# A change to a kernel

A Trainium2 kernel in Tile for eight cores. Each change is traced through the code before it is run; then its result is given, and at the end why.

## The inputs

From the reference program:

~~~python
D_MODEL = 1024
BATCH = 1
SEQ = 512
DEPTH = 2
N_MEM = 256
CONV_CH = D_MODEL // 2
CONV_WIDTH = 31
DIFF_HEADS = 4
DIFF_HEAD_DIM = 64
DIFF_V_DIM = 2 * DIFF_HEAD_DIM
DIFF_QK = DIFF_HEADS * 2 * DIFF_HEAD_DIM
DIFF_WIDTH = DIFF_HEADS * DIFF_V_DIM
IN_COLS = 2 * CONV_CH + 2 * DIFF_QK + DIFF_WIDTH
Q_BLOCK = 128
REL_BUCKETS = 32
REL_MAX_DIST = 128
RWKV_HEAD_DIM = 64
RWKV_HEADS = D_MODEL // RWKV_HEAD_DIM
DECAY_LORA = 64
ICLR_LORA = 64
GATE_LORA = 160
GN_EPS = 64e-5
XATTN_HEADS = 4
XATTN_HEAD_DIM = D_MODEL // XATTN_HEADS
FFN_HIDDEN = 4 * D_MODEL
N_EVEN = (DEPTH + 1) // 2
N_ODD = DEPTH // 2
NORM_EPS = 1e-6
kernel_name = 'hybrid_conv_diffattn_rwkv7_encoder'
~~~

## The kernel

This version passes the check below. Parts that the changes do not touch are left out, as marked.

~~~python
import math
from contextlib import ExitStack
import numpy as np
import concourse.bass as bass
from concourse import mybir
from concourse.kernels.custom_comms import mesh
ALL = ("core_a", "core_b", "hbm")
HEAD = ("core_a", "core_b")
RG = [list(range(8))]
BF = mybir.dt.bfloat16
F16 = mybir.dt.float16
F32 = mybir.dt.float32
ACT = mybir.ActivationFunctionType
OP = mybir.AluOpType
AX = mybir.AxisListType
DBG = None
H3X = False
def input_shard_spec():
    return {
        "rel_bias_table": (None, HEAD),
        "conv_w": (None, None, ALL),
        "conv_b": (None, ALL),
        "rwkv_w_r": (None, None, ALL),
# ... lines 24 to 33 stand in the diff
        "rwkv_k_a": (None, ALL),
        "rwkv_r_k": (None, ALL, None),
        "rwkv_ln_g": (None, ALL),
        "rwkv_ln_b": (None, ALL),
        **({"h3x": (None, None, None, ALL)} if H3X else {}),
        "ffn_w_up": (None, None, ALL),
        "ffn_w_down": (None, ALL, None),
    }
def _buckets():
    rel = np.arange(-511, 512)
    n = np.abs(rel)
    nf = np.maximum(n, 1).astype(np.float32)
    large = 8 + (np.log(nf / np.float32(8)) / np.float32(math.log(16.0)) * np.float32(8)).astype(np.int32)
    large = np.minimum(large, 15)
    b = np.where(rel > 0, 16, 0) + np.where(n < 8, n, large)
    oh = np.zeros((32, 1024), np.float32)
    oh[b, np.arange(1023)] = 1.0
    return oh
def kernel(tc, ins, outs):
    nc = tc.nc
    V, S, G, T, SP = nc.vector, nc.scalar, nc.gpsimd, nc.tensor, nc.sync
    CH = 32
    RS = 1.0 / 16
    NCH = 512 // CH
    oh_d = nc.inline_tensor(_buckets(), name="relpos_onehot")
# ... lines 59 to 66 stand in the diff
    def dbg(name, ap):
        if DBG is None:
            return
        d = nc.dram_tensor("dbg_" + name, list(ap.shape), ap.dtype)
        SP.dma_start(out=d[:], in_=ap)
        DBG.append("dbg_" + name)
    def after(dma, inst):
        if inst is not None:
            tc.add_manual_dep(
                dma.ins,
                inst.ins.name,
                mybir.DependencyInfo(mybir.DependencyClass.Sync, mybir.DependencyReason.DATA),
                reason="pace weight load",
            )
    with (
        tc.sbuf_pool(name="const", bufs=1) as cp,
        tc.sbuf_pool(name="wt", bufs=1) as wp,
# ... lines 84 to 86 left out
    ):
        st = ExitStack()
        l0 = st.enter_context(tc.sbuf_pool(name="l0", bufs=1))
        S.preload_act_table_set("natural_log_exp_and_others")
        pid = SP.partition_id()
        def ps(dtype=F32, name="mm"):
            return pp.tile([128, 512 if dtype == F32 else 1024], dtype, name=name, tag="mm")
        xf = wp.tile([128, 4, 1024], BF, name="xf", tag="u8", bufs=3)
        xv = ins["x"][0].rearrange("(t p) d -> p t d", p=128)
        for t in range(4):
            (SP if t % 2 == 0 else S).dma_start(out=xf[:, t, :], in_=xv[:, t, :])
        bank = cp.tile([128, 128], BF, name="bank")
        V.memset(bank[:], 0.0)
        SP.dma_start(out=bank[0:16, :], in_=ins["norm_mix"].rearrange("l (k p) -> (l k) p", p=128))
        SP.dma_start(out=bank[16:32, :], in_=ins["norm_xattn"].rearrange("l (k p) -> (l k) p", p=128))
        SP.dma_start(out=bank[32:48, :], in_=ins["norm_mem"].rearrange("l (k p) -> (l k) p", p=128))
        SP.dma_start(out=bank[48:64, :], in_=ins["norm_ffn"].rearrange("l (k p) -> (l k) p", p=128))
        SP.dma_start(out=bank[64:72, :], in_=ins["norm_final"].rearrange("(k p) -> k p", p=128))
        SP.dma_start(out=bank[72:120, :], in_=ins["rwkv_mu"].rearrange("o m (k p) -> (o m k) p", p=128))
        win = l0.tile([128, 8, 6, 64], BF, name="win", tag="win")
        w_in = ins["ab_w_in"][0]
        for g in range(4):
            SP.dma_start(
                out=win[:, :, g, :],
                in_=w_in[:, 0:2048].rearrange("(k p) (g c) -> p k g c", p=128, g=4)[:, :, g, bass.ds(pid * 64, 64)],
            )
        xt = l0.tile([64, 1024], BF, name="xt", tag="t2", bufs=2)
        SP.dma_start(out=xt[:], in_=ins["x"][0, bass.ds(pid * 64, 64), :])
        SP.dma_start(
            out=win[:, :, 4:6, :].rearrange("p k a c -> p k (a c)"),
            in_=w_in[:, 2048:2560].rearrange("(k p) (h c) -> p k h c", p=128, c=128)[:, :, bass.ds(pid // 2, 1), :],
        )
        bank2 = cp.tile([128, 128], BF, name="bank2")
        V.memset(bank2[:], 0.0)
        S.dma_start(out=bank2[0:2, :], in_=ins["rwkv_w0"][0])
        S.dma_start(out=bank2[2:4, :], in_=ins["rwkv_a0"][0])
        S.dma_start(out=bank2[4:5, :], in_=ins["rwkv_k_k"][:])
        S.dma_start(out=bank2[5:6, :], in_=ins["rwkv_k_a"][:])
        S.dma_start(out=bank2[6:7, :], in_=ins["rwkv_r_k"].rearrange("o h n -> o (h n)"))
        S.dma_start(out=bank2[7:8, :], in_=ins["rwkv_ln_g"][:])
        S.dma_start(out=bank2[8:9, :], in_=ins["rwkv_ln_b"][:])
        S.dma_start(out=bank2[9:10, :], in_=ins["diff_subln_g"][:])
        cw = ins["conv_w"][0]
        S.dma_start(out=bank2[10:25, :].rearrange("j (two c) -> j two c", two=2), in_=cw[0:30, :].rearrange("(j two) c -> j two c", two=2))
        S.dma_start(out=bank2[25:26, 0:64], in_=cw[30:31, :])
        S.dma_start(out=bank2[26:34, 0:64], in_=ins["conv_ln_g"].rearrange("o (r c) -> (o r) c", c=64))
        S.dma_start(out=bank2[34:42, 0:64], in_=ins["conv_ln_b"].rearrange("o (r c) -> (o r) c", c=64))
        S.dma_start(out=bank2[42:43, 0:64], in_=ins["conv_b"][:])
        S.dma_start(out=bank2[43:44, 0:64], in_=ins["diff_lq1"][:])
        S.dma_start(out=bank2[43:44, 64:128], in_=ins["diff_lq2"][:])
        S.dma_start(out=bank2[44:45, 0:64], in_=ins["diff_lk1"][:])
        S.dma_start(out=bank2[44:45, 64:128], in_=ins["diff_lk2"][:])
        ident = cp.tile([128, 128], BF, name="ident")
        G.memset(ident[:], 1.0)
        G.affine_select(out=ident[:], in_=ident[:], pattern=[[-1, 128]], compare_op=OP.is_equal, fill=0.0, base=0, channel_multiplier=1)
        identh = cp.tile([128, 128], F16, name="identh")
        V.tensor_copy(identh[:], ident[:])
        i64 = cp.tile([128, 128], F16, name="i64")
        V.tensor_scalar(out=i64[:], in0=ident[:], scalar1=64.0, scalar2=None, op0=OP.mult)
        flip = cp.tile([128, 128], BF, name="flip")
        G.memset(flip[:], 1.0)
        G.affine_select(out=flip[:], in_=flip[:], pattern=[[1, 128]], compare_op=OP.is_equal, fill=0.0, base=-127, channel_multiplier=1)
        ohs = l0.tile([32, 1024], BF, name="ohs", tag="t2", bufs=2)
        G.dma_start(out=ohs[:], in_=oh_d[:])
        masks = cp.tile([128, 4, 128], BF, name="masks")
        G.dma_start(out=masks[:], in_=msk_d.rearrange("p (m c) -> p m c", m=4))
        ones = cp.tile([128, 128], BF, name="ones")
        V.memset(ones[:], 1.0)
        bones = cp.tile([128, 128], BF, name="bones")
        V.memset(bones[:], 0.0)
        V.memset(bones[0:64, 0:64], 1.0)
# ... lines 158 to 165 stand in the diff
        V.memset(cst[:, 0:1], 1e-6)
        V.memset(cst[:, 1:2], 1e-5)
        V.memset(cst[:, 2:3], 64e-5 * RS * RS)
        eps6, eps5, epsg = cst[:, 0:1], cst[:, 1:2], cst[:, 2:3]
        gv = cp.tile([128, 128], F32, name="gv")
        gv2 = cp.tile([128, 64], F32, name="gv2")
        t0 = ps(BF)
        T.transpose(t0[:, 0:128], bank[:], ident[:])
        V.tensor_copy(gv[:], t0[:, 0:128])
        t0 = ps(BF)
        T.transpose(t0[:, 0:128], bank2[:], ident[:])
        V.tensor_copy(gv2[:], t0[:, 0:64])
        def rms(h, goff, name, split=False):
            sq = tp.tile([128, 8, 64], BF, name="sq")
            S.activation(sq[:], h[:], ACT.Square)
            hg = tp.tile([128, 8, 64], F32, name="hg")
            V.tensor_tensor(out=hg[:], in0=h[:], in1=gv[:, goff : goff + 8].unsqueeze(2).to_broadcast([128, 8, 64]), op=OP.mult)
# ... lines 183 to 186 left out
            S.activation(rs[:], ss[:, 0:64], ACT.Ln, scale=1.0 / 1024, bias=eps6)
            S.activation(rs[:], rs[:], ACT.Exp, scale=-0.5)
            hn = tp.tile([128, 8, 64], F16, name="hn")
            rb_ = rs[:].unsqueeze(1).to_broadcast([128, 8, 64])
# ... lines 191 to 195 left out
        def split_hl(f):
            hi = tp.tile([128, 8, 64], F16, name="hi")
            S.copy(hi[:], f[:])
            lo = tp.tile([128, 8, 64], F16, name="lo")
            V.tensor_tensor(out=lo[:], in0=f[:], in1=hi[:], op=OP.subtract)
            return hi, lo
        def gather_h(hn, name):
            hall = ap_.tile([128, 8, 512], F16, name="hall", tag="hall")
            mesh.tile_mesh_allgather_device(tc, hall[:], hn[:].rearrange("p k t -> p (k t)"), "R p f -> S p R f", replica_groups=RG)
            return hall[:].rearrange("p r (k t) -> p r k t", k=8)
        def load_big(src, name, inst):
            w = wp.tile([128, 8, 1024], BF, name=name, tag="wbig", bufs=3)
            sv = src.rearrange("(k p) c -> p k c", p=128)
            for q in range(2):
                after(SP.dma_start(out=w[:, 4 * q : 4 * q + 4, :], in_=sv[:, 4 * q : 4 * q + 4, :]), inst)
            return w
        def big(w, *acts):
            o = ps()
            n = 8 * len(acts)
            for d in range(8):
                for i, (a, k) in enumerate((a, k) for a in acts for k in range(8)):
                    T.matmul(o[:, d * 64 : d * 64 + 64], w[:, k, d * 128 : d * 128 + 128], a[:, k, :], start=(i == 0), stop=(i == n - 1))
            return o
        XT = wp.tile([128, 8, 512], BF, name="XT", tag="u8", bufs=3)
        for t in range(4):
            t0 = ps(BF)
            for k in range(8):
                T.transpose(t0[:, k * 128 : k * 128 + 128], xf[:, t, k * 128 : k * 128 + 128], ident[:])
            (S.copy if t % 2 else V.tensor_copy)(XT[:, :, t * 128 : t * 128 + 128], t0[:].rearrange("p (k t) -> p k t", k=8))
        xsq = wp.tile([128, 8, 512], BF, name="xsq", tag="u8", bufs=3)
        for k in range(8):
            if k % 2:
                S.activation(xsq[:, k, :], XT[:, k, :], ACT.Square)
            else:
                V.tensor_tensor(out=xsq[:, k, :], in0=XT[:, k, :], in1=XT[:, k, :], op=OP.mult)
        t0 = ps()
# ... lines 232 to 234 left out
        S.activation(R0[:], t0[:], ACT.Ln, scale=1.0 / 1024, bias=eps6)
        S.activation(R0[:], R0[:], ACT.Exp, scale=-0.5)
        hres = ap_.tile([128, 8, 64], F32, name="hres", tag="hres", bufs=2)
        t0 = ps(BF)
        for k in range(8):
            T.transpose(t0[:, k * 64 : k * 64 + 64], xt[:, k * 128 : k * 128 + 128], ident[0:64, 0:64])
# ... lines 241 to 261 left out
        S.dma_start(out=tabT[:], in_=ins["rel_bias_table"][:])
# ... lines 263 to 267 left out
        S.dma_start(out=fdram[:], in_=fsb[:])
        strip = l0.tile([128, 896], BF, name="strip")
        fap = bass.AP(fdram, 0, [[1, 128], [1, 896]])
        S.dma_start(out=strip[:], in_=fap)
# ... lines 272 to 274 left out
        V.tensor_tensor(out=lp[0:64, 0:1], in0=gv2[0:64, 43:44], in1=gv2[0:64, 44:45], op=OP.mult)
        V.tensor_tensor(out=lp[64:128, 1:2], in0=gv2[64:128, 43:44], in1=gv2[64:128, 44:45], op=OP.mult)
        t0 = ps()
# ... lines 278 to 281 left out
        V.tensor_tensor(out=nlam[:], in0=le[:, 1:2], in1=le[:, 0:1], op=OP.subtract)
        V.tensor_scalar(out=nlam[:], in0=nlam[:], scalar1=-lam_init, scalar2=None, op0=OP.add)
        subg = cp.tile([128, 1], F32, name="subg")
        V.tensor_scalar(out=subg[:], in0=gv2[:, 9:10], scalar1=1.0 - lam_init, scalar2=None, op0=OP.mult)
# ... lines 286 to 294 left out
        V.tensor_tensor(out=ug[:], in0=pu[:], in1=R0[:], op=OP.mult)
        sg = l0.tile([64, 512], F32, name="sg", tag="f2", bufs=3)
        S.activation(sg[:], ug[64:128, :], ACT.Exp, scale=-1.0)
        V.tensor_scalar(out=sg[:], in0=sg[:], scalar1=1e18, scalar2=None, op0=OP.min)
# ... lines 299 to 302 left out
        V.tensor_tensor(out=up[0:64, 15:527], in0=ug[0:64, :], in1=sg[:], op=OP.mult)
        V.tensor_tensor(out=up[64:128, 14:526], in0=ug[0:64, :], in1=sg[:], op=OP.mult)
# ... lines 305 to 307 left out
        V.scalar_tensor_tensor(out=qT[:], in0=pqk[0:64, :], scalar=0.125, in1=R0[0:64, :], op0=OP.mult, op1=OP.mult)
        last0 = V.tensor_tensor(out=kT[:], in0=pqk[64:128, :], in1=R0[64:128, :], op=OP.mult)
# ... lines 310 to 318 left out
        V.tensor_tensor(out=vf[:], in0=pv[:], in1=R0[:], op=OP.mult)
        t0 = ps(F16)
# ... lines 321 to 353 left out
        t0 = ps()
# ... lines 355 to 357 left out
        V.tensor_scalar(out=cmu[:], in0=t0[0:64, 0:64], scalar1=-1.0 / 512, scalar2=None, op0=OP.mult)
        xc = l0.tile([64, 8, 64], F32, name="xc", tag="f2", bufs=3)
        V.tensor_tensor(out=xc[:], in0=crx[:], in1=cmu[:].unsqueeze(1).to_broadcast([64, 8, 64]), op=OP.add)
        xq = l0.tile([64, 8, 64], BF, name="xq", bufs=1)
        S.activation(xq[:], xc[:], ACT.Square)
        t0 = ps()
# ... lines 364 to 368 left out
        V.tensor_tensor(out=xc[:], in0=xc[:], in1=crs[:].unsqueeze(1).to_broadcast([64, 8, 64]), op=OP.mult)
        V.tensor_tensor(out=xc[:], in0=xc[:], in1=gv2[0:64, 26:34].unsqueeze(2).to_broadcast([64, 8, 64]), op=OP.mult)
        V.tensor_tensor(out=xc[:], in0=xc[:], in1=gv2[0:64, 34:42].unsqueeze(2).to_broadcast([64, 8, 64]), op=OP.add)
        xs = l0.tile([64, 8, 64], F32, name="xs", tag="f2", bufs=3)
        S.activation(xs[:], xc[:], ACT.Exp, scale=-1.0)
        V.tensor_scalar(out=xs[:], in0=xs[:], scalar1=1e18, scalar2=None, op0=OP.min)
# ... lines 375 to 384 left out
        after(SP.dma_start(out=memt[:], in_=ins["mem"][0].rearrange("(j p) d -> p j d", p=128)), last0)
# ... lines 386 to 437 left out
        V.scalar_tensor_tensor(out=dv[:], in0=ov[:, :, 1, :], scalar=nlam[:], in1=ov[:, :, 0, :], op0=OP.mult, op1=OP.add)
        dq = l0.tile([128, 256], BF, name="dq", bufs=1)
        S.activation(dq[:], dv[:].rearrange("p h t -> p (h t)"), ACT.Square)
        t0 = ps()
# ... lines 442 to 462 left out
        def xattn(l, h, wq, wo):
            hi, lo = rms(h, 16 + 8 * l, f"xn{l}", split=True)
# ... lines 465 to 481 left out
            for s in range(2):
                S.activation(p_[:, 256 * s : 256 * s + 256], s_[:, 256 * s : 256 * s + 256], ACT.Exp, bias=mx[:, s : s + 1], accum_out=sm[:, s : s + 1])
# ... lines 484 to 486 left out
            for s in range(2):
                V.tensor_scalar(out=p_[:, 256 * s : 256 * s + 256], in0=p_[:, 256 * s : 256 * s + 256], scalar1=sm[:, s : s + 1], scalar2=None, op0=OP.mult)
                for j in range(2):
                    T.transpose(tt[:, (2 * s + j) * 128 : (2 * s + j) * 128 + 128], p_[:, 256 * s + 128 * j : 256 * s + 128 * j + 128], identh[:])
# ... lines 491 to 504 left out
            S.copy(ox[:].rearrange("p k t -> p (k t)"), po[:])
            return residual(big(wo, ox), h)
        def ffn(l, h):
            hn = rms(h, 48 + 8 * l, f"fn{l}")
            HN = gather_h(hn, f"agf{l}")
# ... lines 510 to 513 left out
            for m in range(4):
                o = ps()
                for k in range(8):
                    T.matmul(o[:], wup[l][:, k, m * 128 : m * 128 + 128], HN[:, :, k, :], start=(k == 0), stop=(k == 7))
                rl = fp.tile([128, 512], F32, name="rl", bufs=2)
                S.activation(rl[:], o[:], ACT.Relu, scale=0.125)
                V.tensor_tensor(out=hid[:, m, :], in0=rl[:], in1=rl[:], op=OP.mult)
            fs = fp.tile([128, 8, 8, 64], F16, name="fs")
            for d in range(8):
# ... lines 523 to 525 left out
                ev = S.copy if d % 2 else V.tensor_copy
                first = ev(fs[:, :, d, :], o[:].rearrange("p (s t) -> p s t", s=8))
            fr = fp.tile([128, 8, 512], F16, name="fr")
            mesh.tile_mesh_alltoall_device(tc, fr[:], fs[:].rearrange("p s d t -> p s (d t)"), replica_groups=RG)
# ... lines 530 to 543 left out
        if "h3x" in ins:
# ... lines 545 to 547 left out
            for q in range(3):
                SP.dma_start(out=h3b[:], in_=ins["h3x"][q])
                if q == 0:
                    V.tensor_copy(h3[:], h3b[:])
                else:
                    V.tensor_tensor(out=h3[:], in0=h3[:], in1=h3b[:], op=OP.add)
        wr_ = ins["rwkv_w_r"][0], ins["rwkv_w_k"][0], ins["rwkv_w_v"][0]
        wraw = wp.tile([128, 8, 484], BF, name="wraw", tag="u8", bufs=3)
# ... lines 556 to 582 stand in the diff
        sr = ExitStack()
# ... lines 584 to 651 stand in the diff
        G.memset(smask[:], 1.0)
        G.memset(smask[:, 0, :].rearrange("p (c t) -> p c t", t=CH)[:, :, 0:1], 0.0)
        G.memset(smask[:, 1, :].rearrange("p (c t) -> p c t", t=CH)[:, :, CH - 1 : CH], 0.0)
        hal2 = ap_.tile([128, 8, 512], F16, name="hall", tag="hall")
        AR = hal2[:, 0:4, :].rearrange("p (z r) (q a t) -> p z (r q) a t", z=2, q=2, a=2)
        Bf = rp_.tile([128, 2, 512], F16, name="Bf")
        Kf = rp_.tile([128, 2, 512], F16, name="Kf")
        kd = rp_.tile([128, 2, 512], F16, name="kd")
        wtot = rp_.tile([128, 2, NCH], F32, name="wtot")
        Btok = hal2[:, 4:6, :].rearrange("p z (q t) -> p z q t", q=4)
# ... lines 662 to 670 stand in the diff
            V.tensor_scalar(out=L[:], in0=L[:], scalar1=dc, scalar2=dc, op0=OP.mult, op1=OP.add)
            A = rp_.tile([128, 512], F32, name="A", tag="f512", bufs=5)
            S.activation(A[:], pa[:], ACT.Tanh, scale=0.5, bias=nw0[:, 2 + z : 3 + z])
            V.tensor_scalar(out=A[:], in0=A[:], scalar1=0.5, scalar2=0.5, op0=OP.mult, op1=OP.add)
            c = rp_.tile([128, 512], F32, name="c", tag="f512", bufs=5)
            if z == 0:
                V.tensor_tensor_scan(out=c[:], data0=smask[:, 0, :], data1=L[:], initial=0.0, op0=OP.mult, op1=OP.add)
            else:
                V.tensor_tensor_scan(out=c[:, ::-1], data0=smask[:, 1, ::-1], data1=L[:, ::-1], initial=0.0, op0=OP.mult, op1=OP.add)
            cmid = rp_.tile([128, NCH], F32, name="cmid", tag="cmid", bufs=2)
            cv = c[:].rearrange("p (n t) -> p n t", t=CH)
# ... lines 682 to 688 stand in the diff
            S.activation(Ep[:], c[:], ACT.Exp)
            En = rp_.tile([128, 512], F16, name="En", tag="b512", bufs=5)
            S.activation(En[:], c[:], ACT.Exp, scale=-1.0)
            e = CH - 1 if z == 0 else 0
            wt_ = rp_.tile([128, NCH], F32, name="wt_", tag="wt_", bufs=2)
            V.tensor_copy(wt_[:], cv[:, :, e : e + 1].rearrange("p n t -> p (n t)"))
            if z == 0:
                V.tensor_tensor(out=wt_[:, 0 : NCH - 1], in0=wt_[:, 0 : NCH - 1], in1=cmid[:, 1:NCH], op=OP.add)
# ... lines 697 to 709 stand in the diff
                T.transpose(t0[:, t * 128 : t * 128 + 128], Bf[:, z, t * 128 : t * 128 + 128], identh[:])
                T.transpose(t0[:, 512 + t * 128 : 640 + t * 128], Kf[:, z, t * 128 : t * 128 + 128], identh[:])
            S.copy(Btok[:, z].rearrange("p t c -> p (t c)"), t0[:, 0:512])
# ... lines 713 to 792 stand in the diff
        Pb = rp_.tile([128, 2, NCH, 64], F16, name="Pb")
        for z in range(2):
            pq = ps()
            for h in range(2):
                hs = slice(h * 64, h * 64 + 64)
# ... lines 798 to 807 stand in the diff
            for rg in range(4):
                o = ps()
                for h in range(2):
                    hs = slice(h * 64, h * 64 + 64)
                    rs_ = slice(rg * 32, rg * 32 + 32)
                    for z in range(2):
                        for t in range(4):
                            col = (z * 4 + t) * 64
                            pr_ = prods(z, h, t, rs_, hs)
                            for i_, (l_, r_) in enumerate(pr_):
                                T.matmul(o[hs, col : col + 64], l_, r_, start=(i_ == 0), stop=(i_ == len(pr_) - 1), tile_position=(rg * 32, h * 64))
                banks.append(o[:].rearrange("p (z t j) -> p z t j", z=2, t=4))
            return banks
        for rg, o in enumerate(chunk_mm("P", lambda z, h, t, rs_, hs: [(RB[z, h][rs_, t, 0:64], Btok[rs_, z, t, hs])])):
            V.tensor_tensor(
                out=Pb[:].rearrange("p z (t r) j -> p z t r j", r=4)[:, :, :, rg, :],
                in0=o,
# ... lines 825 to 832 stand in the diff
            V.tensor_tensor(
                out=Zw[:].rearrange("p z (t r) j -> p z t r j", r=4)[:, :, :, rg, :],
                in0=o,
                in1=wtot[:].rearrange("p z (t r) -> p z t r", r=4)[:, :, :, rg].unsqueeze(3).to_broadcast([128, 2, 4, 64]),
                op=OP.mult,
            )
        for i in range(NCH):
            for z in range(2):
                cn = i if z == 0 else NCH - 1 - i
                nx = cn + 1 if z == 0 else cn - 1
                if i == 0:
                    V.tensor_copy(Sb[:, z, nx, :], Zw[:, z, cn, :])
                    continue
                if i < NCH - 1:
                    pst = ps()
                    for h in range(2):
                        hs = slice(h * 64, h * 64 + 64)
                        T.matmul(pst[hs, 0:64], Pb[hs, z, cn, :], Sb[hs, z, cn, :], start=True, stop=True)
                    V.scalar_tensor_tensor(
                        out=Sb[:, z, nx, :], in0=pst[:, 0:64], scalar=wtot[:, z, cn : cn + 1], in1=Zw[:, z, cn, :], op0=OP.mult, op1=OP.add
                    )
                for h in range(2):
                    hs = slice(h * 64, h * 64 + 64)
                    T.matmul(py[hs, cn * CH : cn * CH + CH], Sb[hs, z, cn, :], Qb[hs, z, cn * CH : cn * CH + CH], start=False, stop=False)
# ... lines 857 to 877 stand in the diff
        yrx = rp_.tile([128, 8, 64], F16, name="yrx")
        mesh.tile_mesh_alltoall_device(tc, yrx[:], ysend[:], replica_groups=RG)
        h4 = residual(big(w_o, yrx), h3)
        sr.close()
        dbg("h4", h4[:])
        h5 = xattn(1, h4, wq1, wo1)
        dbg("h5", h5[:])
        h6, _ = ffn(1, h5)
        dbg("h6", h6[:])
        hn = rms(h6, 64, "fin")
        t0 = ps(F16)
        for k in range(8):
            T.transpose(t0[0:64, k * 128 : k * 128 + 128], hn[:, k, :], identh[:])
        fo = ap_.tile([64, 1024], BF, name="fo")
        V.tensor_copy(fo[:], t0[0:64, :])
        fin = wp.tile([64, 8, 1024], BF, name="fin", tag="wbig", bufs=3)
        mesh.tile_mesh_allgather_device(tc, fin[:], fo[:], "R p f -> S p R f", replica_groups=RG)
        SP.dma_start(out=outs[0].rearrange("o (r p) f -> p (o r) f", p=64), in_=fin[:])
~~~

## The check

Each version is built for the chip and then run in the instruction-level simulator with its race detector on. The run must end, and the outputs must be finite and agree with the reference within bounds. A version can fail by a data race, a semaphore race, a deadlock, NaN or inf, wrong values, a read of memory that it has not written, or a refusal by the build. The simulator fills memory that was never written with NaN and refuses most reads of bytes that still belong to an earlier tile. Tile gives a tile its slot at its first write; tiles of one tag take their slots in the order in which the code first writes them, while other ready work may be reordered; a deadlock over slots is found when the kernel is built. The race detector takes semaphore waits and drains, with what follows from them, as order. Queue order serves between TensorE's matmuls and transposes, except in the row-tile case below; on another engine it does not order a compute instruction's write after an earlier compute instruction's read, whatever the distance. It also counts as data races, when nothing orders them, two engines on one PSUM bank and 32-partition quadrant, reads included; two matmuls from different row tiles of one tiling mode into one bank and quadrant; and two Pool instructions in which different Q7 cores both read or both write the same 16 partitions, the cores being counted from each operand's start partition. A wait on an engine's compute instruction covers its earlier compute instructions. Most reads of SBUF or PSUM bytes last written under another tensor's name are refused, padding included.

## Change 1, to the kernel above

~~~diff
--- before.py
+++ after.py
@@ -24,10 +24,8 @@
         "rwkv_w_k": (None, None, ALL),
         "rwkv_w_v": (None, None, ALL),
         "rwkv_w0": (None, None, ALL),
-        "rwkv_w1": (None, None, None, ALL),
         "rwkv_w2": (None, None, None, ALL),
         "rwkv_a0": (None, None, ALL),
-        "rwkv_a1": (None, None, None, ALL),
         "rwkv_a2": (None, None, None, ALL),
         "rwkv_g2": (None, None, ALL),
         "rwkv_k_k": (None, ALL),
@@ -59,8 +57,8 @@
     r_, c_ = np.arange(128)[:, None], np.arange(128)[None, :]
     same = (r_ // CH) == (c_ // CH)
     msk = np.concatenate(
-        [same & (r_ < c_), same & (r_ <= c_), same & (r_ > c_), same & (r_ >= c_)], axis=1
-    ).astype(np.float32)
+        [m.astype(np.float32) * s for m, s in ((same & (r_ < c_), -1), (same & (r_ <= c_), 1), (same & (r_ > c_), -1), (same & (r_ >= c_), 1))], axis=1
+    )
     msk_d = nc.inline_tensor(msk, name="chunk_masks")
     fdram = nc.dram_tensor("relvec", [1, 1024], BF)
     dbgn = []
@@ -158,8 +156,10 @@
         V.memset(bones[64:128, 64:128], 1.0)
         zero = cp.tile([128, 128], BF, name="zero")
         V.memset(zero[:], 0.0)
-        hident = cp.tile([128, 128], BF, name="hident")
-        V.tensor_scalar(out=hident[:], in0=ident[:], scalar1=0.5, scalar2=None, op0=OP.mult)
+        nidh = cp.tile([128, 128], F16, name="nidh")
+        V.tensor_scalar(out=nidh[:], in0=ident[:], scalar1=-1.0, scalar2=None, op0=OP.mult)
+        cent = cp.tile([128, 128], F16, name="cent")
+        V.scalar_tensor_tensor(out=cent[:], in0=bones[:], scalar=-1.0 / 64, in1=ident[:], op0=OP.mult, op1=OP.add)
         ident2 = cp.tile([128, 64], BF, name="ident2")
         V.tensor_tensor(out=ident2[:], in0=ident[:, 0:64], in1=ident[:, 64:128], op=OP.add)
         cst = cp.tile([128, 8], F32, name="cst")
@@ -556,27 +556,31 @@
         G.memset(wraw[:, :, 384:484], 0.0)
         for i in range(3):
             after(SP.dma_start(out=wraw[:, :, i * 128 : i * 128 + 128], in_=wr_[i].rearrange("(k p) c -> p k c", p=128)), last0)
-        for z in range(2):
-            after(SP.dma_start(out=wraw[:, :, 384 + 8 * z : 392 + 8 * z], in_=ins["rwkv_w1"][0, z].rearrange("(k p) c -> p k c", p=128)), last0)
-            after(SP.dma_start(out=wraw[:, :, 416 + 8 * z : 424 + 8 * z], in_=ins["rwkv_a1"][0, z].rearrange("(k p) c -> p k c", p=128)), last0)
+        for i, nm in enumerate(("rwkv_w1", "rwkv_a1")):
+            src = ins[nm][0].rearrange("z (k p) c -> p z k c", p=128)[:, bass.ds(pid // 4, 1), :, bass.ds((pid % 4) * 16, 16)]
+            after(SP.dma_start(out=wraw[:, :, 384 + 32 * i : 400 + 32 * i].unsqueeze(1), in_=src), last0)
         g1v = ins["rwkv_g1"][0].rearrange("(k p) c -> p k c", p=128)
         after(SP.dma_start(out=wraw[:, :, 448:464], in_=g1v[:, :, bass.ds(pid * 16, 16)]), last0)
         after(SP.dma_start(out=wraw[:, :, 480:484], in_=g1v[:, :, bass.ds(pid * 4 + 128, 4)]), last0)
         wB = wp.tile([128, 8, 484], F16, name="wB", tag="u8", bufs=3)
         wA = wp.tile([128, 8, 484], F16, name="wA", tag="u8", bufs=3)
-        for lo, hi, mi in ((0, 128, 0), (128, 256, 2), (256, 384, 3), (384, 416, 1), (416, 448, 4), (448, 484, 5)):
-            mu = gv[:, 72 + 8 * mi : 80 + 8 * mi].unsqueeze(2).to_broadcast([128, 8, hi - lo])
-            G.tensor_tensor(out=wB[:, :, lo:hi], in0=wraw[:, :, lo:hi], in1=mu, op=OP.mult)
-            G.tensor_tensor(out=wA[:, :, lo:hi], in0=wraw[:, :, lo:hi], in1=wB[:, :, lo:hi], op=OP.subtract)
-        lw2 = wp.tile([128, 2, 2, 128], BF, name="lw2")
-        G.memset(lw2[:], 0.0)
+        muh = cp.tile([128, 48], F32, name="muh")
+        muc = cp.tile([128, 48], F32, name="muc")
+        G.tensor_scalar(out=muh[:], in0=gv[:, 72:120], scalar1=0.5, scalar2=None, op0=OP.mult)
+        G.tensor_scalar(out=muc[:], in0=gv[:, 72:120], scalar1=-1.0, scalar2=1.0, op0=OP.mult, op1=OP.add)
+        for lo, hi, mi in ((128, 256, 2), (384, 416, 1), (416, 448, 4), (448, 484, 5), (0, 128, 0), (256, 384, 3)):
+            for w_, m_, e_ in ((wB, muh, V), (wA, muc, G)):
+                e_.tensor_tensor(
+                    out=w_[:, :, lo:hi], in0=wraw[:, :, lo:hi], in1=m_[:, 8 * mi : 8 * mi + 8].unsqueeze(2).to_broadcast([128, 8, hi - lo]), op=OP.mult
+                )
+        lw2 = wp.tile([128, 2, 128], BF, name="lw2")
         lg2 = wp.tile([128, 2, 128], BF, name="lg2")
-        for z in range(2):
-            for i, nm in enumerate(("rwkv_w2", "rwkv_a2")):
-                for r in range(8):
-                    after(SP.dma_start(out=lw2[r * 16 + z * 8 : r * 16 + z * 8 + 8, i, z, :], in_=ins[nm][0, z, r * 8 : r * 8 + 8, :]), last0)
+        G.memset(lg2[:, 1, :], 0.0)
+        for i, nm in enumerate(("rwkv_w2", "rwkv_a2")):
+            after(SP.dma_start(out=lw2[:, i, :], in_=ins[nm][0].rearrange("z r c -> (z r) c")), last0)
         after(SP.dma_start(out=lg2[:, 0, :], in_=ins["rwkv_g2"][0, 0:128, :]), last0)
-        after(SP.dma_start(out=lg2[0:32, 1, :], in_=ins["rwkv_g2"][0, 128:160, :]), last0)
+        for r in range(8):
+            after(SP.dma_start(out=lg2[16 * r : 16 * r + 4, 1, :], in_=ins["rwkv_g2"][0, 128 + 4 * r : 132 + 4 * r, :]), last0)
         w_o = load_big(ins["rwkv_w_o"][0], "w_o", last1)
         wq1 = load_big(ins["xattn_w_q"][1], "wq1", last1)
         wo1 = load_big(ins["xattn_w_o"][1], "wo1", last1)
@@ -584,68 +588,67 @@
         rp_ = sr.enter_context(tc.sbuf_pool(name="rw", bufs=1))
         hn = rms(h3, 8, "rn")
         HN = gather_h(hn, "agr")
-        def shifted(lo, m, i):
-            p1 = ps()
-            for k in range(8):
-                T.matmul(p1[0:m, :], wB[:, k, lo : lo + m], HN[:, :, k, :], start=(k == 0), stop=(k == 7))
-            sb = rp_.tile([128, 514], F16, name="shb")
-            G.memset(sb[:, 0:1], 0.0)
-            G.memset(sb[:, 513:514], 0.0)
-            S.copy(sb[0:m, 1:513], p1[0:m, :])
-            p0 = ps()
-            for k in range(8):
-                T.matmul(p0[0:m, :], wA[:, k, lo : lo + m], HN[:, :, k, :], start=(k == 0), stop=False)
-            T.matmul(p0[0:m, :], hident[0:m, 0:m], sb[0:m, 0:512], start=False, stop=False)
-            T.matmul(p0[0:m, :], hident[0:m, 0:m], sb[0:m, 2:514], start=False, stop=True)
-            return p0
-        kp = shifted(128, 128, 2)
+        hs = wp.tile([128, 8, 8, 64], F16, name="hs", tag="u8", bufs=3)
+        V.tensor_tensor(out=hs[:, 1:8, :, 0:1], in0=HN[:, 0:7, :, 63:64], in1=HN[:, 1:8, :, 1:2], op=OP.add)
+        V.tensor_copy(hs[:, 0, :, 0:1], HN[:, 0, :, 1:2])
+        V.tensor_tensor(out=hs[:, 0:7, :, 63:64], in0=HN[:, 0:7, :, 62:63], in1=HN[:, 1:8, :, 0:1], op=OP.add)
+        V.tensor_copy(hs[:, 7, :, 63:64], HN[:, 7, :, 62:63])
+        for k in range(8):
+            V.tensor_tensor(out=hs[:, :, k, 1:63], in0=HN[:, :, k, 0:62], in1=HN[:, :, k, 2:64], op=OP.add)
+        def shifted(lo, m):
+            o = ps()
+            for k in range(8):
+                T.matmul(o[0:m, :], wA[:, k, lo : lo + m], HN[:, :, k, :], start=(k == 0), stop=False)
+            for k in range(8):
+                T.matmul(o[0:m, :], wB[:, k, lo : lo + m], hs[:, :, k, :], start=False, stop=(k == 7))
+            return o
+        kp = shifted(128, 128)
+        kq = rp_.tile([128, 512], F16, name="kq", tag="b512", bufs=5)
+        S.activation(kq[:], kp[:], ACT.Square, scale=gv2[:, 4:5])
         kT_ = rp_.tile([128, 512], F16, name="kT_")
-        V.tensor_copy(kT_[:], kp[:])
+        S.copy(kT_[:], kp[:])
         kk = rp_.tile([128, 512], F32, name="kk", tag="f512", bufs=5)
         V.tensor_scalar(out=kk[:], in0=kp[:], scalar1=gv2[:, 4:5], scalar2=None, op0=OP.mult)
-        kq = rp_.tile([128, 512], F16, name="kq", tag="b512", bufs=5)
-        S.activation(kq[:], kk[:], ACT.Square)
+        pl = shifted(384, 100)
         t0 = ps()
         T.matmul(t0[:], bones[:], kq[:], start=True, stop=True)
         kr = rp_.tile([128, 512], F32, name="kr", tag="f512", bufs=5)
         V.tensor_scalar(out=kr[:], in0=t0[:], scalar1=1e-24, scalar2=None, op0=OP.max)
         S.activation(kr[:], kr[:], ACT.Ln)
-        S.activation(kr[:], kr[:], ACT.Exp, scale=-0.5)
+        kr_i = S.activation(kr[:], kr[:], ACT.Exp, scale=-0.5)
         kkn = rp_.tile([128, 512], F16, name="kkn")
         V.tensor_tensor(out=kkn[:], in0=kk[:], in1=kr[:], op=OP.mult)
-        nkk = rp_.tile([128, 512], F16, name="nkk")
-        V.tensor_scalar(out=nkk[:], in0=kkn[:], scalar1=-1.0, scalar2=None, op0=OP.mult)
         lsc = cp.tile([128, 1], F32, name="lsc")
-        V.memset(lsc[:], 0.5)
-        V.memset(lsc[0:32, :], 1.0)
-        pl = shifted(384, 100, 0)
+        G.memset(lsc[:], 0.5)
+        G.memset(lsc[0:32, :], 1.0)
         lsg = rp_.tile([128, 512], F32, name="lsg", tag="f512", bufs=5)
-        S.preload_act_table_set("exp_and_others")
-        S.activation(lsg[0:100, :], pl[0:100, :], ACT.Tanh, scale=lsc[0:100, :])
-        lor = [rp_.tile([16, 512], F16, name=f"lor{i}", tag="b512", bufs=5) for i in range(4)]
-        V.tensor_copy(lor[0][:], lsg[0:16, :])
-        V.tensor_copy(lor[1][:], pl[32:48, :])
-        V.tensor_scalar(out=lor[2][:], in0=lsg[64:80, :], scalar1=0.5, scalar2=0.5, op0=OP.mult, op1=OP.add)
-        V.tensor_scalar(out=lor[3][0:4, :], in0=lsg[96:100, :], scalar1=0.5, scalar2=0.5, op0=OP.mult, op1=OP.add)
-        lrx = rp_.tile([128, 4, 512], F16, name="lrx")
-        for i in range(4):
-            n = 16 if i < 3 else 4
-            mesh.tile_mesh_allgather_device(tc, lrx[0 : 8 * n, i, :], lor[i][0:n, :], "R p f -> S (R p) f", replica_groups=RG)
-        rp = shifted(0, 128, 1)
-        rT = rp_.tile([128, 512], F16, name="rT")
-        V.tensor_copy(rT[:], rp[:])
+        ld = S.preload_act_table_set("exp_and_others")
+        after(ld, kr_i)
+        tn = S.activation(lsg[0:100, :], pl[0:100, :], ACT.Tanh, scale=lsc[0:100, :])
+        after(tn, ld)
+        lor = rp_.tile([16, 4, 512], F16, name="lor", tag="a4")
+        G.memset(lor[:, 3, :], 0.0)
+        V.tensor_copy(lor[:, 1, :], pl[32:48, :])
+        V.tensor_copy(lor[:, 0, :], lsg[0:16, :])
+        V.tensor_scalar(out=lor[:, 2, :], in0=lsg[64:80, :], scalar1=0.5, scalar2=0.5, op0=OP.mult, op1=OP.add)
+        V.tensor_scalar(out=lor[0:4, 3, :], in0=lsg[96:100, :], scalar1=0.5, scalar2=0.5, op0=OP.mult, op1=OP.add)
+        lrx = rp_.tile([128, 4, 512], F16, name="lrx", tag="b4")
+        mesh.tile_mesh_allgather_device(tc, lrx[:].rearrange("p i f -> p (i f)"), lor[:].rearrange("p i f -> p (i f)"), "R p f -> S (R p) f", replica_groups=RG)
+        rp = shifted(0, 128)
         rS = rp_.tile([128, 512], F16, name="rS")
-        V.tensor_scalar(out=rS[:], in0=rT[:], scalar1=RS, scalar2=None, op0=OP.mult)
-        vp = shifted(256, 128, 3)
+        S.activation(rS[:], rp[:], ACT.Copy, scale=RS)
+        vp = shifted(256, 128)
         vT = rp_.tile([128, 512], F16, name="vT")
-        V.tensor_copy(vT[:], vp[:])
+        S.copy(vT[:], vp[:])
         t0 = ps(F16)
         for t in range(4):
             T.transpose(t0[:, t * 128 : t * 128 + 128], vT[:, t * 128 : t * 128 + 128], identh[:])
         vtok = rp_.tile([128, 4, 128], F16, name="vtok")
-        V.tensor_scalar(out=vtok[:].rearrange("p t c -> p (t c)"), in0=t0[:, 0:512], scalar1=1.0 / RS, scalar2=None, op0=OP.mult)
+        S.activation(vtok[:].rearrange("p t c -> p (t c)"), t0[:, 0:512], ACT.Copy, scale=1.0 / RS)
         nw0 = cp.tile([128, 4], F32, name="nw0")
         V.tensor_scalar(out=nw0[:], in0=gv2[:, 0:4], scalar1=0.5, scalar2=None, op0=OP.mult)
+        rk16 = cp.tile([128, 1], F32, name="rk16")
+        V.tensor_scalar(out=rk16[:], in0=gv2[:, 6:7], scalar1=1.0 / RS, scalar2=None, op0=OP.mult)
         oka = cp.tile([128, 1], F32, name="oka")
         V.tensor_scalar(out=oka[:], in0=gv2[:, 5:6], scalar1=-1.0, scalar2=1.0, op0=OP.mult, op1=OP.add)
         smask = rp_.tile([128, 2, 512], F16, name="smask")
@@ -662,9 +665,9 @@
         Ktok = hal2[:, 6:8, :].rearrange("p z (q t) -> p z q t", q=4)
         for z in range(2):
             pw = ps()
-            T.matmul(pw[:], lw2[:, 0, z, :], lrx[:, 0, :], start=True, stop=True)
+            T.matmul(pw[:], lw2[64 * z : 64 * z + 64, 0, :], lrx[64 * z : 64 * z + 64, 0, :], start=True, stop=True)
             pa = ps()
-            T.matmul(pa[:], lw2[:, 1, z, :], lrx[:, 1, :], start=True, stop=True)
+            T.matmul(pa[:], lw2[64 * z : 64 * z + 64, 1, :], lrx[64 * z : 64 * z + 64, 1, :], start=True, stop=True)
             L = rp_.tile([128, 512], F32, name="L", tag="f512", bufs=5)
             S.activation(L[:], pw[:], ACT.Tanh, scale=0.5, bias=nw0[:, z : z + 1])
             dc = -0.5 * math.exp(-0.5)
@@ -682,7 +685,7 @@
             V.tensor_copy(cmid[:], cv[:, :, CH // 2 : CH // 2 + 1].rearrange("p n t -> p (n t)"))
             V.tensor_tensor(out=cv, in0=cv, in1=cmid[:].unsqueeze(2).to_broadcast([128, NCH, CH]), op=OP.subtract)
             cm = rp_.tile([128, 512], F32, name="cm", tag="f512", bufs=5)
-            V.tensor_tensor(out=cm[:], in0=c[:], in1=L[:], op=OP.subtract)
+            G.tensor_tensor(out=cm[:], in0=c[:], in1=L[:], op=OP.subtract)
             Em = rp_.tile([128, 512], F16, name="Em", tag="b512", bufs=5)
             S.activation(Em[:], cm[:], ACT.Exp)
             Ep = rp_.tile([128, 512], F16, name="Ep", tag="b512", bufs=5)
@@ -697,13 +700,14 @@
             else:
                 V.tensor_tensor(out=wt_[:, 1:NCH], in0=wt_[:, 1:NCH], in1=cmid[:, 0 : NCH - 1], op=OP.add)
             S.activation(wtot[:, z, :], wt_[:], ACT.Exp)
-            V.tensor_tensor(out=AR[:, z, :, 0, :], in0=nkk[:].rearrange("p (q t) -> p q t", q=4), in1=Em[:].rearrange("p (q t) -> p q t", q=4), op=OP.mult)
+            V.tensor_tensor(out=AR[:, z, :, 0, :], in0=kkn[:].rearrange("p (q t) -> p q t", q=4), in1=Em[:].rearrange("p (q t) -> p q t", q=4), op=OP.mult)
             V.tensor_tensor(out=AR[:, z, :, 1, :], in0=rS[:].rearrange("p (q t) -> p q t", q=4), in1=Ep[:].rearrange("p (q t) -> p q t", q=4), op=OP.mult)
             bz = rp_.tile([128, 512], F16, name="bz", tag="b512", bufs=5)
-            V.tensor_tensor(out=bz[:], in0=kkn[:], in1=A[:], op=OP.mult)
+            G.tensor_tensor(out=bz[:], in0=kkn[:], in1=A[:], op=OP.mult)
             V.tensor_tensor(out=Bf[:, z, :], in0=bz[:], in1=En[:], op=OP.mult)
-            V.tensor_scalar(out=A[:], in0=A[:], scalar1=gv2[:, 5:6], scalar2=oka[:], op0=OP.mult, op1=OP.add)
-            V.tensor_tensor(out=kd[:, z, :], in0=kT_[:], in1=A[:], op=OP.mult)
+            A2 = rp_.tile([128, 512], F32, name="A2", tag="f512", bufs=5)
+            V.tensor_scalar(out=A2[:], in0=A[:], scalar1=gv2[:, 5:6], scalar2=oka[:], op0=OP.mult, op1=OP.add)
+            G.tensor_tensor(out=kd[:, z, :], in0=kT_[:], in1=A2[:], op=OP.mult)
             V.scalar_tensor_tensor(out=Kf[:, z, :], in0=kd[:, z, :], scalar=RS, in1=En[:], op0=OP.mult, op1=OP.mult)
             t0 = ps(F16)
             for t in range(4):
@@ -713,80 +717,80 @@
             V.tensor_copy(Ktok[:, z].rearrange("p t c -> p (t c)"), t0[:, 512:1024])
         pg = ps()
         T.matmul(pg[:], lg2[:, 0, :], lrx[:, 2, :], start=True, stop=False)
-        T.matmul(pg[:], lg2[0:32, 1, :], lrx[0:32, 3, :], start=False, stop=True)
+        T.matmul(pg[:], lg2[:, 1, :], lrx[:, 3, :], start=False, stop=True)
         gt = rp_.tile([128, 512], F16, name="gt")
         S.copy(gt[:], pg[:])
         bo = rp_.tile([128, 512], F16, name="bo", tag="b512", bufs=5)
         ks = rp_.tile([128, 512], F32, name="ks", tag="f512", bufs=5)
         G.tensor_tensor(out=ks[:], in0=kd[:, 0, :], in1=kd[:, 1, :], op=OP.add)
-        V.scalar_tensor_tensor(out=bo[:], in0=rT[:], scalar=gv2[:, 6:7], in1=ks[:], op0=OP.mult, op1=OP.mult)
+        V.scalar_tensor_tensor(out=bo[:], in0=rS[:], scalar=rk16[:], in1=ks[:], op0=OP.mult, op1=OP.mult)
         t0 = ps()
         T.matmul(t0[:], bones[:], bo[:], start=True, stop=True)
         bon = rp_.tile([128, 512], F16, name="bon")
         V.tensor_tensor(out=bon[:], in0=t0[:], in1=vT[:], op=OP.mult)
-        GM, RB = {}, {}
-        for z in range(2):
-            for h in range(2):
-                hs = slice(h * 64, h * 64 + 64)
-                if h == 0:
-                    gmz = wp.tile([128, 2, 4, 3, 128], F16, name="gmz", tag="u8", bufs=3)
-                gm = gmz[:, h]
-                mt1 = rp_.tile([128, 4, 128], F16, name="mt1", tag="mt1", bufs=2)
-                m1 = rp_.tile([128, 4, 128], F16, name="m1", tag="m1", bufs=2)
-                pm = ps()
+        GM, RB, MP, MT = {}, {}, {}, {}
+        groups = [(z, h) for z in range(2) for h in range(2)]
+        for z, h in groups:
+            hs_ = slice(h * 64, h * 64 + 64)
+            if h == 0:
+                gmz = wp.tile([128, 2, 4, 4, 128], F16, name="gmz", tag="u8", bufs=3)
+            gm = gmz[:, h]
+            m1 = rp_.tile([128, 4, 128], F16, name="m1", tag="nm", bufs=8)
+            pm = ps()
+            for t in range(4):
+                tsl = slice(t * 128, t * 128 + 128)
+                pg_ = ps()
+                T.matmul(pg_[:, 0:256], Bf[hs_, z, tsl], AR[hs_, z, t].rearrange("p a t -> p (a t)"), start=True, stop=True)
+                T.matmul(pg_[:, 256:512], Kf[hs_, z, tsl], AR[hs_, z, t].rearrange("p a t -> p (a t)"), start=True, stop=True)
+                T.matmul(pm[:, tsl], AR[hs_, z, t, 0, :], Bf[hs_, z, tsl], start=True, stop=True)
+                mk = masks[:, 2 * z : 2 * z + 2, :].unsqueeze(1).to_broadcast([128, 2, 2, 128])
+                ov_ = gm[:, t].rearrange("p (m a) c -> p m a c", m=2)
+                if t < 3:
+                    V.tensor_tensor(out=ov_, in0=pg_[:].rearrange("p (m a c) -> p m a c", m=2, a=2), in1=mk, op=OP.mult)
+                else:
+                    S.copy(gm[:, t].rearrange("p m c -> p (m c)"), pg_[:])
+                    G.tensor_tensor(out=ov_, in0=ov_, in1=mk, op=OP.mult)
+            S.copy(m1[:].rearrange("p t c -> p (t c)"), pm[:])
+            G.tensor_tensor(out=m1[:], in0=m1[:], in1=masks[:, 2 - 2 * z, :].unsqueeze(1).to_broadcast([128, 4, 128]), op=OP.mult)
+            GM[z, h] = gm
+            MT[z, h] = [gm[:, t, 0, :] for t in range(4)]
+            MP[z, h] = [m1[:, t, :] for t in range(4)]
+        for z, h in groups:
+            hs_ = slice(h * 64, h * 64 + 64)
+            pr = ps()
+            for t in range(4):
+                T.matmul(pr[:, t * 128 : t * 128 + 64], AR[hs_, z, t, 0, :], nidh[hs_, hs_], start=True, stop=True)
+                T.matmul(pr[:, t * 128 + 64 : t * 128 + 128], GM[z, h][:, t, 2, :], vtok[:, t, hs_], start=True, stop=True)
+            rb = rp_.tile([128, 4, 128], F16, name="rb", tag="rb", bufs=8)
+            S.copy(rb[:].rearrange("p t c -> p (t c)"), pr[:])
+            RB[z, h] = rb
+        lev = int(math.log2(CH))
+        for li in range(lev):
+            for z, h in groups:
+                MTp, Mp, rb = MT[z, h], MP[z, h], RB[z, h]
+                if li < lev - 1:
+                    pt_ = ps()
+                    for t in range(4):
+                        T.matmul(pt_[:, t * 128 : t * 128 + 128], Mp[t], MTp[t], start=True, stop=True)
+                    nmt = rp_.tile([128, 4, 128], F16, name="nmt", tag="nmt", bufs=8)
+                    V.tensor_copy(nmt[:].rearrange("p t c -> p (t c)"), pt_[:])
+                    MT[z, h] = [nmt[:, t, :] for t in range(4)]
+                    if li < lev - 2:
+                        pm_ = ps()
+                        for t in range(4):
+                            T.matmul(pm_[:, t * 128 : t * 128 + 128], MTp[t], Mp[t], start=True, stop=True)
+                        nm = rp_.tile([128, 4, 128], F16, name="nm", tag="nm", bufs=8)
+                        (V.tensor_copy if h else S.copy)(nm[:].rearrange("p t c -> p (t c)"), pm_[:])
+                        MP[z, h] = [nm[:, t, :] for t in range(4)]
+                pr = ps()
+                T.matmul(pr[:], identh[:], rb[:].rearrange("p t c -> p (t c)"), start=True, stop=False)
                 for t in range(4):
-                    tsl = slice(t * 128, t * 128 + 128)
-                    pg_ = ps()
-                    T.matmul(pg_[:, 0:256], Bf[hs, z, tsl], AR[hs, z, t].rearrange("p a t -> p (a t)"), start=True, stop=True)
-                    T.matmul(pg_[:, 256:512], Kf[hs, z, tsl], AR[hs, z, t].rearrange("p a t -> p (a t)"), start=True, stop=True)
-                    T.matmul(pm[:, tsl], AR[hs, z, t, 0, :], Bf[hs, z, tsl], start=True, stop=True)
-                    V.tensor_tensor(out=mt1[:, t, :], in0=pg_[:, 0:128], in1=masks[:, 2 * z, :], op=OP.mult)
-                    V.tensor_tensor(out=gm[:, t, 0, :], in0=pg_[:, 128:256], in1=masks[:, 2 * z + 1, :], op=OP.mult)
-                    V.tensor_tensor(
-                        out=gm[:, t, 1:3, :],
-                        in0=pg_[:, 256:512].rearrange("p (m c) -> p m c", m=2),
-                        in1=masks[:, 2 * z : 2 * z + 2, :],
-                        op=OP.mult,
-                    )
-                V.tensor_tensor(
-                    out=m1[:],
-                    in0=pm[:].rearrange("p (t c) -> p t c", t=4),
-                    in1=masks[:, 2 - 2 * z, :].unsqueeze(1).to_broadcast([128, 4, 128]),
-                    op=OP.mult,
-                )
-                GM[z, h] = gm
-                pr = ps()
-                for t in range(4):
-                    T.matmul(pr[:, t * 128 : t * 128 + 64], AR[hs, z, t, 0, :], identh[hs, hs], start=True, stop=True)
-                    T.matmul(pr[:, t * 128 + 64 : t * 128 + 128], gm[:, t, 1, :], vtok[:, t, hs], start=True, stop=True)
-                MTp = [mt1[:, t, :] for t in range(4)]
-                Mp = [m1[:, t, :] for t in range(4)]
-                rb = rp_.tile([128, 4, 128], F16, name="rb", tag="rb", bufs=6)
-                S.copy(rb[:].rearrange("p t c -> p (t c)"), pr[:])
-                lev = int(math.log2(CH))
-                for li in range(lev):
-                    pr = ps()
-                    T.matmul(pr[:], identh[:], rb[:].rearrange("p t c -> p (t c)"), start=True, stop=False)
-                    for t in range(4):
-                        T.matmul(pr[:, t * 128 : t * 128 + 128], MTp[t], rb[:, t, :], start=False, stop=(t == 3))
-                    nrb = rp_.tile([128, 4, 128], F16, name="rb", tag="rb", bufs=6)
-                    if li < lev - 1:
-                        pt_ = ps()
-                        for t in range(4):
-                            T.matmul(pt_[:, t * 128 : t * 128 + 128], Mp[t], MTp[t], start=True, stop=True)
-                        nmt = rp_.tile([128, 4, 128], F16, name="nmt", tag="nmt", bufs=2)
-                        V.tensor_copy(nmt[:].rearrange("p t c -> p (t c)"), pt_[:])
-                        if li < lev - 2:
-                            pm_ = ps()
-                            for t in range(4):
-                                T.matmul(pm_[:, t * 128 : t * 128 + 128], MTp[t], Mp[t], start=True, stop=True)
-                            nm = rp_.tile([128, 4, 128], F16, name="nm", tag="nm", bufs=2)
-                            S.copy(nm[:].rearrange("p t c -> p (t c)"), pm_[:])
-                            Mp = [nm[:, t, :] for t in range(4)]
-                        MTp = [nmt[:, t, :] for t in range(4)]
-                    S.copy(nrb[:].rearrange("p t c -> p (t c)"), pr[:])
-                    rb = nrb
-                RB[z, h] = rb
+                    T.matmul(pr[:, t * 128 : t * 128 + 128], MTp[t], rb[:, t, :], start=False, stop=(t == 3))
+                nrb = rp_.tile([128, 4, 128], F16, name="rb", tag="rb", bufs=8)
+                last_rb = S.copy(nrb[:].rearrange("p t c -> p (t c)"), pr[:])
+                RB[z, h] = nrb
+        ld = S.preload_act_table_set("natural_log_exp_and_others")
+        after(ld, last_rb)
         py = pp.tile([128, 512], F32, name="py", tag="mm")
         T.matmul(py[:], zero[:], vT[:], start=True, stop=False)
         Qb = rp_.tile([128, 2, 512], F16, name="Qb")
@@ -798,10 +802,10 @@
                 gm, rb = GM[z, h], RB[z, h]
                 for t in range(4):
                     tsl = slice(t * 128, t * 128 + 128)
-                    T.matmul(pq[hs, tsl], rb[:, t, 0:64], gm[:, t, 0, :], start=True, stop=False)
+                    T.matmul(pq[hs, tsl], rb[:, t, 0:64], gm[:, t, 1, :], start=True, stop=False)
                     T.matmul(pq[hs, tsl], identh[hs, hs], AR[hs, z, t, 1, :], start=False, stop=True)
-                    T.matmul(py[hs, tsl], rb[:, t, 64:128], gm[:, t, 0, :], start=False, stop=False)
-                    T.matmul(py[hs, tsl], vtok[:, t, hs], gm[:, t, 2, :], start=False, stop=False)
+                    T.matmul(py[hs, tsl], rb[:, t, 64:128], gm[:, t, 1, :], start=False, stop=False)
+                    T.matmul(py[hs, tsl], vtok[:, t, hs], gm[:, t, 3, :], start=False, stop=False)
             S.copy(Qb[:, z, :], pq[:])
         def chunk_mm(name, prods):
             banks = []
@@ -825,8 +829,8 @@
                 in1=ident2[:].unsqueeze(1).unsqueeze(1).to_broadcast([128, 2, 4, 64]),
                 op=OP.add,
             )
-        Sb = rp_.tile([128, 2, NCH, 64], F16, name="Sb")
-        Zw = rp_.tile([128, 2, NCH, 64], F16, name="Zw")
+        Sb = rp_.tile([128, 2, NCH, 64], F16, name="Sb", tag="b4")
+        Zw = rp_.tile([128, 2, NCH, 64], F16, name="Zw", tag="a4")
         for rg, o in enumerate(
             chunk_mm("Z", lambda z, h, t, rs_, hs: [(Btok[rs_, z, t, hs], RB[z, h][rs_, t, 64:128]), (Ktok[rs_, z, t, hs], vtok[rs_, t, hs])])
         ):
@@ -857,21 +861,17 @@
         T.matmul(py[:], zero[:], vT[:], start=False, stop=True)
         yb = rp_.tile([128, 512], F16, name="yb", tag="b512", bufs=5)
         S.copy(yb[:], py[:])
-        t0 = ps()
-        T.matmul(t0[:], bones[:], yb[:], start=True, stop=True)
-        ym = rp_.tile([128, 512], F32, name="ym", tag="f512", bufs=5)
-        S.activation(ym[:], t0[:], ACT.Copy, scale=-1.0 / 64)
-        yc = rp_.tile([128, 512], F32, name="yc", tag="f512", bufs=5)
-        V.tensor_tensor(out=yc[:], in0=py[:], in1=ym[:], op=OP.add)
+        pyc = ps()
+        T.matmul(pyc[:], cent[:], yb[:], start=True, stop=True)
         yq = rp_.tile([128, 512], F16, name="yq", tag="b512", bufs=5)
-        S.activation(yq[:], yc[:], ACT.Square)
+        S.activation(yq[:], pyc[:], ACT.Square)
         t0 = ps()
         T.matmul(t0[:], bones[:], yq[:], start=True, stop=True)
-        S.preload_act_table_set("natural_log_exp_and_others")
+        yc = rp_.tile([128, 512], F32, name="yc", tag="f512", bufs=5)
         yr = rp_.tile([128, 512], F32, name="yr", tag="f512", bufs=5)
         S.activation(yr[:], t0[:], ACT.Ln, scale=1.0 / 64, bias=epsg)
         S.activation(yr[:], yr[:], ACT.Exp, scale=-0.5)
-        V.scalar_tensor_tensor(out=yc[:], in0=yc[:], scalar=gv2[:, 7:8], in1=yr[:], op0=OP.mult, op1=OP.mult)
+        V.scalar_tensor_tensor(out=yc[:], in0=pyc[:], scalar=gv2[:, 7:8], in1=yr[:], op0=OP.mult, op1=OP.mult)
         V.scalar_tensor_tensor(out=yc[:], in0=yc[:], scalar=gv2[:, 8:9], in1=bon[:], op0=OP.add, op1=OP.add)
         ysend = rp_.tile([128, 8, 64], F16, name="ysend")
         V.tensor_tensor(out=ysend[:].rearrange("p s t -> p (s t)"), in0=yc[:], in1=gt[:], op=OP.mult)
~~~

### Trace

1. Hunks, in order.
 - Shard spec: `rwkv_w1` and `rwkv_a1` are no longer sharded.
 - Masks: strict ones carry -1.
 - Constants: `hident` goes; `nidh` and `cent` (F16) come.
 - Weights: `wraw` loads by `pid`; `muh`/`muc`; `wB` on V, `wA` on G; `lw2` is [128,2,128]; `lg2[:,1,:]` is spread at 16r.
 - Projection: `hs` (tag u8), new `shifted`, one `lor` (a4), one `lrx` (b4) and one all-gather, table-load deps, `rk16`.
 - z loop: K=64 `lw2` matmuls, `cm`, `bz`, `kd` on G, new `A2` (f512).
 - Chunk solve: groups interleaved, `gmz` with four planes, tags nm, nmt and rb at 8.
 - Output: gm indices 1 and 3, `Sb`/`Zw` in b4/a4, `pyc` through `cent`.

2. LoRA loading. Source `"z (k p) c -> p z k c"` cut by `bass.ds(pid // 4, 1)` and `bass.ds((pid % 4) * 16, 16)` has shape [128,1,8,16]; the destination `.unsqueeze(1)` has the same. Core 0: z=0, columns 0..15. Core 3: z=0, 48..63. Core 7: z=1, 48..63. Full width is 64, so the spec must stop sharding it, and it does. Columns 400:416 and 432:448 keep the zeros of `G.memset(wraw[:, :, 384:484], 0.0)`.

3. Does the gather match `lw2`? `"R p f -> S (R p) f"` puts core R, row p at 16R+p. Core 5, row 2 lands at 82 = 64 + 18: z=1, column 18. `lw2` from `(z r) c` has row 64+18. The slices `64 * z : 64 * z + 64` start both operands at partition 0 or 64. `pw` and `pa` are separate bank-sized tiles, one matmul each, so no row tiles meet in a bank without an evacuation between.

4. Gate. `lor[0:4,3]` of core R goes to 16R..16R+3, holding columns 128+4R onward. `lg2[16 * r : 16 * r + 4, 1, :]` takes `g2[128 + 4 * r : 132 + 4 * r]`. The other twelve rows are memset in both `lor[:, 3, :]` and `lg2[:, 1, :]`, so K=128 meets zeros and not NaN. `lor` planes 0, 1 and 2 are all 16 rows of rows 0, 32 and 64 of the `shifted(384, 100)` result. Every byte sent has a writer.

5. Shift. The old result is h·(W−μW) plus half the neighbours' μW. Now `muc` = 1−μ and `muh` = μ/2 with `hs` = h(t−1)+h(t+1). Indices 8·mi: mi=0 reads 0..7, mi=5 reads 40..47 of 48. `hs` coverage: t=1..62 by eight adds; t=0 for r=1..7 from `HN[:, 0:7, :, 63:64]`, r=0 from t=1 alone; t=63 for r=0..6 with `HN[:, 1:8, :, 0:1]`, r=7 alone. All 64 positions for 8 cores and 8 k are written once, with zero at both sequence ends.

6. The name `hs` is a tile captured by `shifted` and later rebound to slices. Is it called after that? The calls are kp, pl, rp and vp; the solve uses `hs_`, and `hs = slice` first comes in the Qb loop. Closed by that order.

7. Tag u8, three 8 KiB slots. After `xf`, `XT`, `xsq` in the printed code come `wraw`, `wB`, `wA`, `hs`, `gmz`(z=0), `gmz`(z=1). `hs` needs `wraw` freed, which needs the six column groups on V and G; none waits on `hs`. Both `gmz` take slots of `wB`, `wA` or `hs`, all done after `vp`. `gmz` is 2·4·4·128·2 = 8192 bytes, `hs` 8192, `xf` 8192: the slot does not grow. No cycle.

8. f512, five slots: `kk`, `kr`, `lsg`, then L, A, c, cm, A2 per z. At `A2` of z=0 the slots of `kk`, `kr` and `lsg` have served c, cm and A2. For z=1, L takes the slot of L(z=0), freed after `cm`, and A the next free one. Each release needs only earlier instructions. b512 holds Em, Ep, En, bz per z: four of five. a4: `lor` is read by the gather, then `Zw`. b4: `lrx` ends at the `pg` matmul, then `Sb`.

9. Reads of `Sb` in a reused slot: z=0 writes 1..15 and reads 1..15; z=1 writes 14..0 and reads 14..0, since i=0 continues. `Zw` is written for all four rg. No `lrx` or `lor` bytes are read under a new name.

10. Signs. AR plane 0 is now +kkn·Em where it was −kkn·Em. `mk` for z is masks 2z (−1) and 2z+1 (+1), so planes are B strict negative, B inclusive, K strict negative, K inclusive. `m1` uses `masks[:, 2 - 2 * z]`, index 2 or 0, both −1. `pr` multiplies AR0 by `nidh`, restoring the sign, and plane 2 by vtok. Qb and py read plane 1, 1 and 3. Every use of AR0 in the diff is compensated once.

11. Doubling. Each group reads `MTp, Mp, rb` before rebinding, so level li multiplies rb by the old power, as before. lev=5: nmt at li 0..3, nm at li 0..2; li=3 uses the Mp of li=2, li=4 the MT of li=3. nm: four `m1` live plus one new is 5 of 8; nmt and rb also reach 5. The bank of `pr` opens with a full 512-column `start=True`, then adds: one group.

12. PSUM and engines. G touches PSUM? `cm`, `bz`, `kd`, `ks` read SBUF tiles; t=3 goes through `S.copy(gm[:, t]...)` first, and `m1` likewise. `kp`, `pl` and `pyc` are read by S and V; Tile serialises same-bank pairs within one tensor, as the PSUM bank rule of the Trainium skill's PSUM page needs. `scalar_tensor_tensor` on `pyc` and `yr` has one PSUM input.

13. Pool cores. The overlapping memsets `lsc[:]` and `lsc[0:32, :]` both start at partition 0, so core k serves the same rows. All other new G operands start at 0 as well. V's new two-input ops have both inputs at partition 0, so the quadrant hang of the Vector page does not arise from them.

14. Table loads. `after(ld, kr_i)` and `after(tn, ld)` run the Ln/Exp of kr, then the load, then Tanh. `after(ld, last_rb)`: both L and A Tanh are upstream of the solve; `wtot`'s Exp may fall later, and exp is in that set too by the ScalarE page. Whether `preload_act_table_set` returns an instruction is not printed.

15. Output. `cent` = I − bones/64, symmetric, entries 63/64 and −1/64 exact in F16; `pyc` is y minus its head mean, from F16 `yb`. `yc` is first written after `yr`; no slot trouble. Bonus: rS·(16·r_k)·ks equals r·r_k·ks.

16. Space. rw: 14 KiB of solve tags become 24; `shb`, `nkk`, `rT` and a second 4 KiB tile go, about 7 KiB. Net about +3 KiB, plus under 1 KiB in cp and −0.5 KiB in wp. The total cannot be formed from the printed lines.

17. Weighing. No fault is established. Left over are space and the return value of the table load, both unseen. The riskiest new access is the K=128 gate matmul over `lrx[:, 3, :]`, closed by `G.memset(lor[:, 3, :], 0.0)`. The forecast is a pass.

Verdict before the run: it passes the check (chance of passing: 77 in 100).

### Result

The version produced NaN or inf.

~~~text
concourse.bass_interp.WorkerFailure: Worker process crashed during simulation: 1 (exit code 1), 2 (exit code 1), 3 (exit code 1), 4 (exit code 1), 5 (exit code 1), 6 (exit code 1), 7 (exit code 1), 8 (exit code 1)
Worker 1 raised bass_rust.NonfiniteError: gmz_1602 has 5 nonfinite elements, 0.00762939453125%
(The other workers' errors are in this exception's `raised`, and on stderr.)
~~~

## Trying a fix

The message counts 5 nonfinite elements in `gmz`. That share, 0.00762939453125%, makes 65536 elements, which is 128 x 512: the size of the write `S.copy(gm[:, t].rearrange("p m c -> p (m c)"), pg_[:])` at t=3. It narrows raw products to F16 before `mk` removes any. A log-decay step in `L` lies between -exp(-0.5), about -0.61, and 0. Entries on the masked side can then carry growth over up to 31 steps of a 32-column chunk, near exp(18.8), while F16 ends at 65504, about exp(11.1). Infinity times a zero mask would be NaN. The old code masked from F32 PSUM. `S.copy(m1[:]..., pm[:])` has the same slip. A repair must keep F32 until the mask is applied. F32 scratch does this and leaves the work on S and G; masking on V would give up the split.

~~~diff
--- before.py
+++ after.py
@@ -749,8 +749,10 @@
                     V.tensor_tensor(out=ov_, in0=pg_[:].rearrange("p (m a c) -> p m a c", m=2, a=2), in1=mk, op=OP.mult)
                 else:
-                    S.copy(gm[:, t].rearrange("p m c -> p (m c)"), pg_[:])
-                    G.tensor_tensor(out=ov_, in0=ov_, in1=mk, op=OP.mult)
-            S.copy(m1[:].rearrange("p t c -> p (t c)"), pm[:])
-            G.tensor_tensor(out=m1[:], in0=m1[:], in1=masks[:, 2 - 2 * z, :].unsqueeze(1).to_broadcast([128, 4, 128]), op=OP.mult)
+                    graw = rp_.tile([128, 512], F32, name="graw", tag="f512", bufs=5)
+                    S.copy(graw[:], pg_[:])
+                    G.tensor_tensor(out=ov_, in0=graw[:].rearrange("p (m a c) -> p m a c", m=2, a=2), in1=mk, op=OP.mult)
+            mraw = rp_.tile([128, 512], F32, name="mraw", tag="f512", bufs=5)
+            S.copy(mraw[:], pm[:])
+            G.tensor_tensor(out=m1[:], in0=mraw[:].rearrange("p (t c) -> p t c", t=4), in1=masks[:, 2 - 2 * z, :].unsqueeze(1).to_broadcast([128, 4, 128]), op=OP.mult)
             GM[z, h] = gm
             MT[z, h] = [gm[:, t, 0, :] for t in range(4)]
~~~

Products of order exp(19) fit in F32, and the zero mask makes them zero before F16 is written, for `gmz` and `m1` alike. The eight scratch tiles are 2 KiB each in the existing five f512 slots, so the space does not grow. Each is freed after one G read that waits only on its copy, so no slot cycle arises. G still reads only SBUF from partition 0. What remains is a second fault hidden in the later, unreached code. Chance of passing: 80 in 100.

The patched version passed the check.

The run confirms that F32 scratch before the mask clears the nonfinite values and lets the whole kernel pass; the patched version was not run on a chip. It does not test the `m1` hunk alone. The fault is cured and the S and G split kept, at the cost of more f512 tiles. "up to 31 steps" and "near exp(18.8)" hold for `Ep`: `cm` leaves out its own step, so `Em` with `En` reaches 32 steps, about exp(19.4). "A repair must keep F32 until the mask is applied" is stricter than the rule: the values must stay finite until the mask is applied, and F32 is one format whose range allows that.

## Why change 1 failed

The deciding rule is the order of mask and narrowing: F16 ends at 65504, and inf × 0 is NaN. It comes from the arithmetic of the printed code. Before the change V multiplied `pg_` and `pm` by `masks` straight from F32 PSUM, so an entry that the mask discards was zero before F16 was written.

On a chip the run would be harmed if the F16 write gives inf, as the message shows: the mask makes NaN, which enters the GM matmuls.

The trace in hindsight. Step 12 went wrong. It met "t=3 goes through `S.copy(gm[:, t]...)` first, and `m1` likewise" and tested only that G avoids PSUM. The output dtype was never checked: `gmz` and `m1` are F16, while `pg_` and `pm` are F32. The t < 3 branch, which the patched version leaves alone, shows the safe order.

Step 10 checked the signs of the masked planes but not the size of the masked-out entries. The bound could be formed from the printed `dc`, `CH`, `cmid`, `Em` and `En`. Step 17's "No fault is established" therefore fails, and its riskiest access was the wrong choice. The space and slot counts were not what failed; the trace named no second fault.

To carry over. When a change evacuates PSUM to F16 before a mask that used to act on the F32 values, bound the entries the mask would discard, since one that overflows can become inf and then NaN under multiplication by zero.
